# A change to a kernel

A Trainium2 kernel in Tile for eight cores. Each change is traced through the code before it is run; then its result is given, and at the end why.

## The inputs

From the reference program:

~~~python
D_MODEL = 1024
BATCH = 1
SEQ = 1024
DEPTH = 1
PLE_DIM = 256
D_CONF = D_MODEL // 2
D_SC = D_MODEL // 2
N_GROUPS_CONF = 8
N_GROUPS_SC = 8
CONF_KERNEL = 31
SC_KERNEL = 3
FFN_KERNEL = 3
D_FF = 2816
EPS = 1e-6
W_IN_COLS = 2 * D_CONF + 3 * D_SC + 2 * D_MODEL
GRID_W = 64
CTX_LEN = 256
D_MIX = D_MODEL
D_ATTN = D_MIX // 2
D_POOL = D_MIX - D_ATTN
MLA_HEADS = 4
QK_NOPE_DIM = 128
QK_ROPE_DIM = 64
QK_HEAD_DIM = QK_NOPE_DIM + QK_ROPE_DIM
V_HEAD_DIM = D_ATTN // MLA_HEADS
Q_LORA_RANK = 256
KV_LORA_RANK = 128
ROPE_AXIS_DIM = QK_ROPE_DIM // 2
ROPE_BASE = 10000.0
POOL_WINDOWS = (2, 4, 8, 16)
POOL_GROUPS = len(POOL_WINDOWS)
POOL_GROUP_DIM = D_POOL // POOL_GROUPS
Q_BLOCK = 128
NORM_EPS = 1e-6
OFF_CQ = 0
OFF_CKV = OFF_CQ + Q_LORA_RANK
OFF_KR = OFF_CKV + KV_LORA_RANK
OFF_GA = OFF_KR + QK_ROPE_DIM
OFF_PIN = OFF_GA + D_ATTN
OFF_GP = OFF_PIN + D_POOL
D_IN_PROJ = OFF_GP + D_POOL
_drawn_inputs = setup_float32
def setup_float32(seed=0):
    out = dict(first_inputs(seed))
    for name, value in second_inputs(seed + 1).items():
        if name != "x":
            out[name + "_2"] = value
    return out
def setup_float32(seed=0):
    import zlib
    import numpy as np
    out = dict(_drawn_inputs(seed))
    spreads = {}
    factors = {'b_gate': 8.0,
     'conv_a_b': 4.79,
     'ln_a_g': 3.21,
     'ln_a_b': 8.0,
     'conv_f_b': 6.214,
     'g_ple': 7.987,
     'ctx_2': 8.0,
     'c_ctx_2': 8.0,
     'b_mod_2': 5.488,
     'norm_g_2': 3.107,
     'q_lora_g_2': 8.0,
     'w_uq_2': 4.478,
     'kv_lora_g_2': 8.0,
     'q_norm_g_2': 8.0,
     'k_norm_g_2': 8.0,
     'pool_scale_2': 4.412}
    for name, (base, spread) in spreads.items():
        noise = np.random.default_rng([zlib.crc32(name.encode()), seed]).standard_normal(out[name].shape)
        drawn = base * np.exp(spread * noise) if base else spread * noise
        out[name] = __import__('jax').numpy.asarray(drawn.astype(out[name].dtype))
    for name, factor in factors.items():
        out[name] = (out[name] * factor).astype(out[name].dtype)
    return out
def setup_inputs():
    return {k: jnp.asarray(v).astype(jnp.bfloat16) for k, v in setup_float32(0).items()}
~~~

## The kernel

This version passes the check below. Parts that the changes do not touch are left out, as marked.

~~~python
import numpy as np
from concourse import mybir, bass
from concourse.replica_groups import PhysicalAddress, get_dma_mask_from_physical, logical_to_physical_core_id
BF = mybir.dt.bfloat16
FP = mybir.dt.float32
HF = mybir.dt.float16
I32 = mybir.dt.int32
ACT = mybir.ActivationFunctionType
OP = mybir.AluOpType
AX = mybir.AxisListType
EPS = 1e-6
ALL8 = ("core_a", "core_b", "hbm")
GROUPS = [list(range(8))]
FS = 352
def input_shard_spec():
    return {
        "p": (None, None, ALL8, None),
        "ctx_2": (None, ALL8, None),
        "w_mod_2": (None, None, ALL8),
        "w_down": (None, ALL8, None),
        "conv_f_w": (None, None, ALL8),
        "conv_f_b": (None, ALL8),
    }
# ... lines 24 to 46 left out
def _rot():
    m = np.zeros((128, 128), np.float16)
    for b in (0, 64):
        for h in (0, 32):
            for i in range(16):
                m[b + h + 16 + i, b + h + i] = -1.0
                m[b + h + i, b + h + 16 + i] = 1.0
    return m
def kernel(tc, ins, outs):
    nc = tc.nc
    pid = nc.partition_id()
    tab_d = nc.inline_tensor(_tables(), name="tables")
    rot_d = nc.inline_tensor(_rot(), name="rotm")
    with tc.sbuf_pool(name="sb", bufs=1) as sb, tc.sbuf_pool(name="wp", bufs=11) as wp:
        _body(tc, nc, pid, tab_d, rot_d, sb, wp, ins, outs)
def _body(tc, nc, pid, tab_d, rot_d, sb, wp, ins, outs):
    V, S, G, T = nc.vector, nc.scalar, nc.gpsimd, nc.tensor
    cur = {"p": sb}
    E = mybir.EngineType
    order = tc.manual_schedule(engines={E.Activation, E.Pool, E.SP})
    order.__enter__()
    def st(shape, dt, name):
        return cur["p"].tile(shape, dt, name=name)
    def bcast(ap, n):
        return ap.unsqueeze(2).to_broadcast([ap.shape[0], ap.shape[1], n])
    def midb(ap, k):
        return ap.unsqueeze(1).to_broadcast([ap.shape[0], k, ap.shape[1]])
    def kview(ap, cols):
        return ap.rearrange("(k p) n -> p k n", p=128)[:, :, cols]
    W = {}
    def preload(name):
        S.preload_act_table_set(name)
    TANH, LNEXP, GELU = "exp_and_others", "natural_log_exp_and_others", "gelu_apprx_tanh_and_others"
    t = wp.tile([128, 4096], BF, name="w_in512", tag="w")
    W["in512"] = t[:].rearrange("p (k n) -> p k n", k=8)
    S.dma_start(out=W["in512"][:, 0:4, :], in_=kview(ins["w_in"][0], slice(512, 1024))[:, 0:4, :])
# ... lines 83 to 89 left out
    ident = st([128, 128], BF, "ident")
    ident16 = st([128, 128], HF, "ident16")
    G.affine_select(out=ident[:], in_=ones[:], pattern=[[1, 128]], compare_op=OP.is_equal, fill=0.0, base=0,
                    channel_multiplier=-1)
    V.tensor_copy(ident16[:], ident[:])
    ident2 = st([128, 128], BF, "ident2")
    V.tensor_scalar(ident2[:], ident[:], 2.0, None, OP.mult)
    epsc = st([128, 4], FP, "epsc")
    V.memset(epsc[:, 3:4], 192 * EPS * EPS)
    V.memset(epsc[:, 0:1], EPS)
    V.memset(epsc[:, 1:2], EPS * EPS)
    V.memset(epsc[:, 2:3], 192 * EPS)
    def onesc(v, name):
        t = st([128, 128], BF, name)
        V.memset(t[:], v)
        return t
    o1024, o512, o256, o128, ohalf = (onesc(v, "o%d" % i) for i, v in
                                      enumerate((1.0 / 1024, 1.0 / 512, 1.0 / 256, 1.0 / 128, 0.5)))
# ... lines 108 to 112 left out
    def wload(key, src, k, n):
        t = wp.tile([128, 4096], BF, name="w_" + key, tag="w")
        v = t[:, 0 : k * n].rearrange("p (k n) -> p k n", k=k)
        nc.sync.dma_start(out=v, in_=src)
        W[key] = v
    rows = {t: 0 for t in "ABCD"}
    def vec(t, key, ap):
        n = ap.shape[0]
        r = rows[t]
        nc.sync.dma_start(out=pvs_[t][r : r + n, 0 : ap.shape[1]], in_=ap)
        col[key] = (t, r)
        rows[t] = r + n
        assert rows[t] <= 128, rows
    def vrow(t, key, ap):
        vec(t, key, ap.rearrange("(r c) -> r c", c=128))
    def flatw(key):
        return ins[key][0].rearrange("k (t c) -> (k t) c", c=128)
    s1g = tc.sbuf_pool(name="s1", bufs=1)
    s1 = s1g.__enter__()
    x = ins["x"][0]
    tab = st([128, 1025], FP, "tab")
    tv = tab_d[:, :, :]
    ctxr = st([32, 1024], BF, "ctxr")
# ... lines 136 to 142 left out
    nc.sync.dma_start(out=W["in512"][:, 4:8, :], in_=kview(ins["w_in"][0], slice(512, 1024))[:, 4:8, :])
    nc.sync.dma_start(out=tab[:, 0:1], in_=tv[bass.ds(pid, 1), :, 0:1].rearrange("a p f -> (a p) f"))
    vrow("A", "g_mix", ins["g_mix"][0])
    w_in = ins["w_in"][0]
    def win(c0):
        wload("in%d" % c0, kview(w_in, slice(c0, c0 + 512)), 8, 512)
# ... lines 149 to 175 left out
    win(3072)
    for key, src in (("gq", "q_norm_g_2"), ("gk", "k_norm_g_2")):
        g = ins[src]
        vec("C", key, g[:, 0:128])
        r = rows["C"]
        nc.sync.dma_start(out=pvs_["C"][r : r + 1, 64:128], in_=g[:, 128:192])
        vec("C", key + "2", g[:, 128:192])
        if key == "gq":
            win(4096)
    wload("bout", ins["w_b_out"][0].rearrange("(k p) n -> p k n", p=128), 4, 1024)
# ... lines 186 to 188 left out
    mod_w = wp.tile([128, 4096], BF, name="mod_w", tag="w")[:, 0:3072].rearrange("p (k n) -> p k n", k=8)
# ... lines 190 to 193 left out
    for i in range(2):
        t = wp.tile([128, 4096], BF, name="w_up%d" % i, tag="w")
        wu = t[:, 0 : 8 * FS].rearrange("p (k h n) -> p k h n", k=4, h=2)
        for h in range(2):
            nc.sync.dma_start(out=wu[:, :, h, :], in_=w_up[:, 4 * i : 4 * i + 4, h, bass.ds(pid * FS, FS)])
        W["up%d" % i] = wu
    psg, ssg = tc.psum_pool(name="ps", bufs=6), tc.psum_pool(name="pss", bufs=2)
    psp, pss = psg.__enter__(), ssg.__enter__()
    def pt(n, w, dt=FP):
        t = psp.tile([128, 512], FP, name="mm", tag="mm")
        v = t[:] if dt == FP else t[:].bitcast(dt)
        return v[:, 0 : n * w].rearrange("p (n w) -> p n w", n=n)
    def stat(w, n=1):
        t = pss.tile([128, 512], FP, name="st", tag="st")
        return t[:, 0:w] if n == 1 else t[:, 0 : n * w].rearrange("p (n w) -> p n w", n=n)
    def mm(out, pairs):
        n = len(pairs)
        for i, (a, b) in enumerate(pairs):
            T.matmul(out, a, b, start=(i == 0), stop=(i == n - 1))
    def zmm(key, mt, out, rhs, K=8):
        w = W[key]
        mm(out, [(w[:, k, mt * 128 : mt * 128 + 128], rhs(k)) for k in range(K)])
    def rsqrt(out, in_, eps, scale=None):
        rws, n = out.shape[0], out.shape[1]
        v, y2 = (sb.tile([128, 130], FP, name="nt%d" % i, tag="nt%d" % i, bufs=2)[0:rws, 0:n] for i in range(2))
        if scale is None:
            V.tensor_scalar(v, in_, eps, None, OP.add)
        else:
            V.tensor_scalar(v, in_, scale, eps, OP.mult, OP.add)
        V.tensor_scalar(y2.bitcast(I32), v.bitcast(I32), 1, None, OP.logical_shift_right)
        V.tensor_scalar(out.bitcast(I32), y2.bitcast(I32), -1.0, 1597463007.0, OP.mult, OP.add)
        for _ in range(2):
# ... lines 226 to 228 left out
    def lnexp(out, in_, bias):
        sh = list(out.shape)
        t = sb.tile([128, 512], FP, name="lnt", tag="lnt", bufs=2)[0 : sh[0], 0 : int(np.prod(sh[1:]))]
        if len(sh) == 3:
            t = t.rearrange("p (a b) -> p a b", a=sh[1])
        S.activation(t, in_, ACT.Ln, bias=bias)
        S.activation(out, t, ACT.Exp, scale=-0.5)
    pvT = {t: sb.tile([128, 128], FP, name="pvT" + t) for t in "ABCD"}
    def pv_ready(t):
        ps = pt(1, 128, BF)[:, 0, :]
        T.transpose(ps, pvs_[t][:], ident[:])
        V.tensor_copy(pvT[t][:], ps)
    def pcol(key, i=0, n=1):
        t, r = col[key]
        return pvT[t][:, r + i : r + i + n]
    ssx = st([128, 2], FP, "ssx")
    V.memset(ssx[:], 1.0)
# ... lines 246 to 249 left out
    lx = st([128, 2], FP, "lx")
    S.activation(lx[:], ssx[:], ACT.Ln, scale=1.0 / 1024, bias=epsc[:, 0:1])
    S.activation(rx[:], lx[:], ACT.Exp, scale=-0.5)
    preload(TANH)
    dm = st([128, 128], HF, "dm")
    V.tensor_scalar(dm[:], ident16[:], rx[:, 0:1], None, OP.mult)
    dh = st([32, 32], HF, "dh")
    V.tensor_scalar(dh[:], ident16[0:32, 0:32], rx[0:32, 1:2], tab[0:32, 0:1], OP.mult, OP.mult)
    hT = st([128, 8, 160], HF, "hT")
    xT = st([128, 8, 128], BF, "xT")
    pv_ready("A")
    for g in range(4):
        ps = pt(2, 160)
        for i in range(2):
            k = 2 * g + i
            T.matmul(ps[:, i, 0:32], x_halo[:, k * 128 : k * 128 + 128], dh[:], start=(i == 0), stop=False)
            T.matmul(ps[:, i, 32:160], x_main[:, k * 128 : k * 128 + 128], dm[:], start=False, stop=(i == 1))
        if g == 3:
            for i in range(2):
                S.activation(hT[:, 6 + i, :], ps[:, i, :], ACT.Copy, scale=pcol("g_mix", 6 + i))
        else:
            V.tensor_tensor(hT[:, 2 * g : 2 * g + 2, :], ps, bcast(pcol("g_mix", 2 * g, 2), 160), OP.mult)
    pv_ready("B")
    big0 = sb.tile([128, 16384], BF, name="big0", tag="big")
    da = big0[:, 0 : 31 * 512].rearrange("p (t c w) -> p t c w", t=31, c=4)
    for ct in range(4):
        G.affine_select(out=da[:, :, ct, :], in_=bcast(pvT["B"][:, ct : ct + 121 : 4], 128),
                        pattern=[[0, 31], [1, 128]], compare_op=OP.is_equal, fill=0.0, base=0, channel_multiplier=-1)
    db = st([128, 12, 128], BF, "db")
    G.affine_select(out=db[:], in_=bcast(pcol("conv_b_w", 0, 12), 128), pattern=[[0, 12], [1, 128]],
                    compare_op=OP.is_equal, fill=0.0, base=0, channel_multiplier=-1)
    pv_ready("D")
    lng_h = sb.tile([128, 8], FP, name="lng_h")
    V.tensor_scalar(lng_h[:, 0:4], pcol("ln_a_g", 0, 4), 0.5, None, OP.mult)
    V.tensor_scalar(lng_h[:, 4:8], pcol("ln_a_b", 0, 4), 0.5, None, OP.mult)
    tg = st([128, 4, 158], HF, "tg")
    a = st([128, 4, 158], HF, "a")
    for g in range(2):
        ps = pt(2, 158)
        for i in range(2):
            zmm("in512", 2 * g + i, ps[:, i, :], lambda k: hT[:, k, 2:160])
        S.activation(tg[:, 2 * g : 2 * g + 2, :], ps, ACT.Tanh, scale=0.5)
    for g in range(2):
        ps = pt(2, 158)
        for i in range(2):
            zmm("in0", 2 * g + i, ps[:, i, :], lambda k: hT[:, k, 2:160])
        V.scalar_tensor_tensor(a[:, 2 * g : 2 * g + 2, :], tg[:, 2 * g : 2 * g + 2, :], 1.0, ps, OP.add, OP.mult)
    ps = pt(8, 128, BF)
    for k in range(8):
        T.transpose(ps[:, k, :], x_main[:, k * 128 : k * 128 + 128], ident[:])
    S.copy(xT[:], ps)
    scc = st([128, 4, 130], HF, "scc")
    cv = st([128, 4, 130], HF, "cv")
    scb = st([128, 4, 128], HF, "scb")
    for g in range(2):
        ps = pt(2, 130)
        for i in range(2):
            zmm("in1536", 2 * g + i, ps[:, i, :], lambda k: hT[:, k, 30:160])
        S.copy(scc[:, 2 * g : 2 * g + 2, :], ps)
    c = st([128, 4, 128], FP, "c")
    c16 = st([128, 4, 128], HF, "c16")
    def conva(g):
        ps = pt(2, 128)
        for i in range(2):
            ct = 2 * g + i
            r = col["conv_a_b"][1] + ct
            for k in range(31):
                T.matmul(ps[:, i, :], da[:, k, ct, :], a[:, ct, k : k + 128], start=(i == 0 and k == 0), stop=False)
            T.matmul(ps[:, i, :], pvs_["D"][:], ident2[:, r : r + 1].to_broadcast([128, 128]), start=False, stop=(i == 1))
        S.activation(c[:, 2 * g : 2 * g + 2, :], ps, ACT.Copy, scale=0.5)
        V.tensor_copy(c16[:, 2 * g : 2 * g + 2, :], c[:, 2 * g : 2 * g + 2, :])
    conva(0)
    for g in range(2):
        ps = pt(2, 130)
# ... lines 324 to 327 left out
    ps = pt(4, 128)
# ... lines 329 to 332 left out
    ps = pt(4, 128)
# ... lines 334 to 338 left out
    def gates(off, half, dst):
        ps = pt(4, 128)
        w = W["in%d" % (2560 + off + 512 * half)]
        for mt in range(4):
            r = col["b_gate"][1] + off // 128 + half * 4 + mt
            for k in range(8):
                T.matmul(ps[:, mt, :], w[:, k, mt * 128 : mt * 128 + 128], hT[:, k, 32:160],
                         start=(mt == 0 and k == 0), stop=False)
            T.matmul(ps[:, mt, :], pvs_["D"][:], ident[:, r : r + 1].to_broadcast([128, 128]), start=False, stop=(mt == 3))
        S.activation(dst[:, 4 * half : 4 * half + 4, :], ps, ACT.Tanh, scale=0.5)
# ... lines 349 to 388 left out
        pa = pt(4, 128)
# ... lines 390 to 399 left out
    x1 = sb.tile([128, 8, 128], FP, name="x1", tag="x13")
# ... lines 401 to 404 left out
    big1 = sb.tile([128, 2, 2, 8, 512], HF, name="big1", tag="big")
    h2g = big1[:, 0]
    rsg = st([128, 1024], FP, name="rsg")
    ss = stat(128)
# ... lines 409 to 411 left out
    with tc.collective(replica_groups=GROUPS, shared_outs=[h2g, rsg[:], modg[:]], sems=4) as cx:
        ps = pt(3, 2)
# ... lines 414 to 417 left out
        ps = pt(8, 32)
# ... lines 419 to 436 left out
        for g in range(2):
            cx.wait_inc(cx.sems[g], inc, acquire=[h2g[:, g]])
        cx.wait_inc(cx.sems[2], inc2, acquire=[rsg[:]])
        cx.wait_inc(cx.sems[3], inc3, acquire=[modg[:]])
    preload(GELU)
    s1g.__exit__(None, None, None)
# ... lines 443 to 445 left out
    dn = wp.tile([128, 4096], BF, name="w_dn", tag="w")[:, 0:3072].rearrange("p (k n) -> p k n", k=3)
# ... lines 447 to 457 left out
    t = wp.tile([128, 4096], BF, name="w2a", tag="w")
# ... lines 459 to 462 left out
    t = wp.tile([128, 4096], BF, name="wsm", tag="w")
# ... lines 464 to 472 left out
    mod = sb.tile([128, 24, 2], FP, name="mod")
    scg = sb.tile([128, 8, 2], FP, name="scg")
    hh = st([128, 8, 128], HF, "hh")
# ... lines 476 to 491 left out
    MW = (128, 128, 96)
    def up_mm(ps, mt, h, c, ks):
        w = MW[mt]
        for k in ks:
            T.matmul(ps[0:w, :], W["up%d" % (k // 4)][:, k % 4, h, 128 * mt : 128 * mt + w],
                     h2g[:, k // 4, 4 * c : 4 * c + 4, (k % 4) * 128 : (k % 4) * 128 + 128],
                     start=(k == 0), stop=(k == 7))
    def cfw(k, mt):
        return pcol("cfw%d" % k, mt) if mt < 2 else pcol("cfwt", k)
    def gate_copy(pg, pv, mt, c):
        w = MW[mt]
        o = 512 * c
        V.tensor_tensor(gs[0:w, mt, 2 + o : 514 + o], pg[0:w, :], rsg[0:w, o : o + 512], OP.mult)
        vc = s2.tile([128, 512], HF, name="vc", tag="vc", bufs=2)
        vs = s2.tile([128, 512], HF, name="vs", tag="vs", bufs=2)
        S.copy(vc[0:w, :], pv[0:w, :])
        G.tensor_tensor(vs[0:w, :], vc[0:w, :], rsg[0:w, o : o + 512], OP.mult)
        return vs
    def gate_tail(vs, mt, c):
        w = MW[mt]
        o = 512 * c
        fg = s2.tile([128, 512], FP, name="fg", tag="fg", bufs=2)
        ge = s2.tile([128, 512], HF, name="ge", tag="ge", bufs=2)
        b = pcol("cfb", mt) if mt < 2 else pcol("cfb2")
        V.tensor_scalar(fg[0:w, :], gs[0:w, mt, o : o + 512], cfw(0, mt)[0:w], b[0:w], OP.mult, OP.add)
        for k in (1, 2):
            V.scalar_tensor_tensor(fg[0:w, :], gs[0:w, mt, o + k : o + k + 512], cfw(k, mt)[0:w], fg[0:w, :],
                                   OP.mult, OP.add)
        S.activation(ge[0:w, :], fg[0:w, :], ACT.Gelu_apprx_tanh)
        V.tensor_tensor(ff[0:w, mt, o : o + 512], ge[0:w, :], vs[0:w, :], OP.mult)
    def bank():
        return pt(1, 512)[:, 0, :]
    def modulation():
# ... lines 525 to 534 left out
        for g in range(2):
            ps = pt(4, 128)
            for i in range(4):
                dg = s2.tile([128, 128], HF, name="dg", tag="dg", bufs=2)
# ... lines 539 to 572 left out
    PC = ((0, 4), (4, 2), (6, 2))
    def piece(h, p):
        m0, n = PC[p]
        v = big1[:, h].rearrange("p a r f -> p (a r f)")[:, 1024 * m0 : 1024 * (m0 + n)]
        return v.rearrange("p (r f) -> p r f", r=8)
    part = [piece(0, p) for p in range(3)]
    red = [piece(1, p) for p in range(3)]
    with tc.collective(replica_groups=GROUPS, shared_outs=red, sems=3) as cx:
# ... lines 581 to 597 left out
        for p in range(3):
            cx.wait_inc(cx.sems[p], inc, acquire=[red[p]])
    for key, c0 in (("ga", 448), ("gp", 1472)):
        t = wp.tile([128, 4096], BF, name="w_" + key, tag="w")
# ... lines 602 to 607 left out
    def warm(n):
        ps = pt(1, 512)[:, 0, :]
        for _ in range(n):
            T.matmul(ps, ident[:], W["pin"][:, 0, :], start=True, stop=True)
    cur["p"] = sb
    pvs = s2.tile([128, 8, 128], HF, name="pvs")
    pT = s2.tile([128, 2, 128], BF, name="pT")
    x2 = s2.tile([128, 8, 128], FP, name="x2")
    x2p = s2.tile([128, 8, 128], FP, name="x2p")
    tp = ff[:].rearrange("p a b -> p (a b)").bitcast(FP)[:, 0:1024].rearrange("p (a b) -> p a b", a=8)
    th = h2
    def ple():
        ps = pt(2, 128, BF)
        for k in range(2):
            T.transpose(ps[:, k, :], pr[:, k * 128 : k * 128 + 128], ident[:])
        S.copy(pT[:], ps)
        for g in range(2):
            ps = pt(4, 128)
            for i in range(4):
                zmm("ple", 4 * g + i, ps[:, i, :], lambda k: pT[:, k, :], K=2)
            S.activation(pvs[:, 4 * g : 4 * g + 4, :], ps, ACT.Copy, scale=0.5)
    ple()
    preload(LNEXP)
    ss = stat(128)
    pgb = [pt(4, 128), pt(4, 128)]
    def pg(b, k0, k1):
        for k in range(k0, k1):
            for i in range(4):
                T.matmul(pgb[b][:, i, :], W["pg%d" % b][:, k, 128 * i : 128 * i + 128], xg[:, k, :],
                         start=(k == 4 and i == 0), stop=(k == 7 and i == 3))
# ... lines 638 to 644 left out
        ps = pt(n, 128)
# ... lines 646 to 659 left out
    for k in range(8):
        T.matmul(ss, o1024[:], sqt[:, k, :], start=(k == 0), stop=(k == 7))
    pg(0, 6, 8)
    pg(1, 0, 4)
    pg(1, 6, 8)
    wqt = lambda k, i: wq[:, k, 128 * i : 128 * i + 128]
    ce = pt(1, 68)[:, 0, :]
    for i in range(2):
        mm(ce[:, 33 * i : 33 * i + 33], [(wqt(k, 2 + i), hhc[:, k, :]) for k in range(8)])
    for i in range(2):
        mm(ce[:, 66 + i : 67 + i], [(wqt(k, i), hhc[:, k, 32:33]) for k in range(8)])
    lnexp(rsf[:], ss, epsc[:, 0:1])
    preload(TANH)
    x3 = sb.tile([128, 8, 128], FP, name="x3", tag="x13")
    for g in range(2):
        es = slice(4 * g, 4 * g + 4)
        V.tensor_tensor(tp[:, es, :], pgb[g], midb(rsf[:], 4), OP.mult)
        S.activation(th[:, es, :], tp[:, es, :], ACT.Tanh, scale=0.5)
    preload(LNEXP)
    V.tensor_copy(cbs[:], ce)
# ... lines 680 to 682 left out
    for g in range(2):
# ... lines 684 to 686 left out
        if g == 0:
            G.tensor_tensor(sqt[:, es, :], x3[:, es, :], x3[:, es, :], OP.mult)
        else:
            S.activation(sqt[:, es, :], x3[:, es, :], ACT.Square)
        V.tensor_tensor(xg[:, es, :], x3[:, es, :], bcast(gfs[:, es], 128), OP.mult)
    warm(9)
    ss2 = stat(128)
    cqps, kkps = pt(2, 128), pt(2, 128)
    def latents(k0, k1):
        for b, ps in ((1, kkps), (0, cqps)):
            for k in range(k0, k1):
                for i in range(2):
                    T.matmul(ps[:, i, :], wqt(k, 2 * b + i), xg[:, k, :], start=(k == 0 and i == 0),
                             stop=(k == 7 and i == 1))
# ... lines 701 to 704 left out
    warm(2)
    lnexp(rsf[:], ss2, epsc[:, 1:2])
    V.memset(qrr[:], 0.0)
    V.memset(edg[:, 0:1, :], 0.0)
    V.memset(edg[:, 9:10, :], 0.0)
    s2g.__exit__(None, None, None)
    s3g = tc.sbuf_pool(name="s3", bufs=1, reuse_waits="tile")
    s3 = s3g.__enter__()
    cur["p"] = s3
    ckv = st([128, 160], HF, "ckv")
    ckb = st([128, 160], HF, "ckb")
    cq2 = st([128, 2, 128], HF, "cq2")
    cqa = st([128, 8, 32], HF, "cqa")
    rcv = st([128, 8, 32], HF, "rcv")
    GB = [st([128, 480], HF, "GB%d" % g) for g in range(2)]
    big2 = sb.tile([128, 16384], HF, name="big2", tag="big")
    def cut(o, *dims):
        v = big2[:, o : o + int(np.prod(dims))]
        return v if len(dims) == 1 else v.rearrange("p (a b) -> p a b", a=dims[0])
    ed = st([128, 64], HF, "ed")
    KVp = [cut(3840 * g, 8, 480) for g in range(2)]
    KVc = cut(7680, 8, 160)
    def zpin(i):
        zmm("pin", i, upin[:, i, :], lambda k: hh[:, k, :])
    def hhx(g):
        es = slice(4 * g, 4 * g + 4)
        G.tensor_tensor(hh[:, es, :], xg[:, es, :], midb(rsf[:], 4), OP.mult)
        G.tensor_tensor(hh[:, es, :], hh[:, es, :], bcast(mod[:, es, 0], 128), OP.add)
    V.tensor_tensor(kk0[:, :, 0:128], kkps, midb(rsf[:], 2), OP.mult)
    V.tensor_tensor(cq2[:], cqps, midb(rsf[:], 2), OP.mult)
    for k in range(2):
        V.tensor_scalar(cqa[:, :, 16 * k : 16 * k + 16], cq2[:, k, :].rearrange("p (s i) -> p s i", s=8),
                        bqv[:, k : k + 1], None, OP.add)
    sq_ckv = st([128, 160], BF, "sq_ckv")
    S.activation(sq_ckv[:], kk0[:, 0, :], ACT.Square, bias=cbs[:, 32:33])
    ss = stat(160)
    mm(ss, [(o128[:], sq_ckv[:])])
    warm(2)
    rckv = st([128, 160], FP, "rckv")
    lnexp(rckv[:], ss, epsc[:, 0:1])
    krs = st([128, 160], BF, "krs")
    S.activation(krs[:], kk0[:, 1, :], ACT.Square, bias=cbs[:, 65:66])
    kr16 = st([128, 160], HF, "kr16")
    V.tensor_scalar(kr16[:], kk0[:, 1, :], cbs[:, 65:66], gk2[:, 1:2], OP.add, OP.mult)
    V.tensor_scalar(ckb[:], kk0[:, 0, :], cbs[:, 32:33], pcol("kv_lora_g_2"), OP.add, OP.mult)
    ps_rot = pt(1, 128)[:, 0, :]
    mm(ps_rot, [(rotm, kr16[:, 0:128])])
    krt = st([128, 128], FP, "krt")
    V.tensor_tensor(krt[:], kr16[:, 0:128], tab[:, 1:129], OP.mult)
    V.tensor_tensor(ckv[:], ckb[:], rckv[:], OP.mult)
    krr = st([128, 160], FP, "krr")
    V.tensor_tensor(krr[:, 0:128], ps_rot, tab[:, 129:257], OP.mult)
    V.tensor_copy(krr[:, 128:160], kr16[:, 128:160])
    V.tensor_tensor(krr[:, 0:128], krr[:, 0:128], krt[:], OP.add)
# ... lines 759 to 761 left out
    for g in range(2):
        ps = pt(2, 160)
        for i in range(2):
            h = 2 * g + i
            mm(ps[:, i, :], [(wukv[:, 256 * h : 256 * h + 128], ckv[:])])
        kps.append(ps)
        S.activation(ksq[:, 2 * g : 2 * g + 2, :], ps, ACT.Square)
    rk = [st([128, 2, 160], FP, "rk%d" % g) for g in range(2)]
    def kstat(g):
        ss = stat(160, 2)
        T.matmul(ss, ohalf[:], midb(krs[:], 2), start=True, stop=False)
        T.matmul(ss, ones[:], ksq[:, 2 * g : 2 * g + 2, :], start=False, stop=True)
        lnexp(rk[g][:], ss, epsc[:, 2:3])
    def kout(g):
        V.scalar_tensor_tensor(GB[g][:].rearrange("p (h w) -> p h w", h=3)[:, 0:3:2, :], kps[g], gk2[:, 0:1], rk[g][:],
                               OP.mult, OP.mult)
        for j in range(2):
            sl = slice(64 * j, 64 * j + 64)
            V.tensor_tensor(GB[g][sl, 160:320], krr[sl, :], rk[g][sl, j, :], OP.mult)
    qn_ps = pt(4, 128)
    qr_ps = pt(2, 128)
    with tc.collective(replica_groups=GROUPS, shared_outs=[rcv[:], KVp[0], KVp[1], KVc], sems=5) as cx:
        def send(i, dst, src, **kw):
            return cx.remote_dma_broadcast_einops(dst, src, remote_sem=cx.sems[i], **(kw or dict(repeat="R p f -> S p R f")))
        hhx(0)
        i0 = send(0, rcv[:], cqa[:], rearrange="R p S f -> S p R f")
        hhx(1)
        cx.wait_inc(cx.sems[0], i0, acquire=[rcv[:]])
        cqv = [rcv[:, :, 16 * k : 16 * k + 16].rearrange("p n i -> p i n") for k in range(2)]
        sqc = st([128, 2, 128], BF, "sqc")
        for k in range(2):
            S.activation(sqc[:, k, :].rearrange("p (i n) -> p i n", n=8), cqv[k], ACT.Square)
        sqs = st([128, 128], BF, "sqs")
        V.tensor_tensor(sqs[:], sqc[:, 0, :], sqc[:, 1, :], OP.add)
        kstat(0)
        kout(0)
        i1 = send(1, KVp[0][:, :, 0:320], GB[0][:, 0:320])
        i1 = send(2, KVp[0][:, :, 320:480], GB[0][:, 320:480])
        for h in range(4):
            mm(qn_ps[:, h, :].rearrange("p (i n) -> p i n", n=8),
               [(wuqg[:, k, 192 * h : 192 * h + 128], cqv[k]) for k in range(2)])
        for h in range(4):
            sl = slice(64 * (h % 2), 64 * (h % 2) + 64)
            mm(qr_ps[sl, h // 2, :].rearrange("p (i n) -> p i n", n=8),
               [(wuqg[:, k, 192 * h + 128 : 192 * h + 192], cqv[k]) for k in range(2)])
        qsq = st([128, 6, 128], BF, "qsq")
        S.activation(qsq[:, 0:4, :], qn_ps, ACT.Square)
        S.activation(qsq[:, 4:6, :], qr_ps, ACT.Square)
        kstat(1)
        kout(1)
        i1 = send(3, KVp[1], GB[1][:])
        i5 = send(4, KVc, ckv[:])
        qr16 = st([128, 256], HF, "qr16")
        V.tensor_scalar(qr16[:].rearrange("p (n w) -> p n w", n=2), qr_ps, pcol("gq2"), None, OP.mult)
        ss = stat(128, 4)
        T.matmul(ss, oce[:], midb(sqs[:], 4), start=True, stop=False)
        T.matmul(ss.rearrange("p n w -> p (n w)"), ones[:], qsq[:, 0:4, :].rearrange("p n w -> p (n w)"), start=False, stop=False)
        for h in range(4):
            T.matmul(ss[:, h, :], omask[:, h % 2, :], qsq[:, 4 + h // 2, :], start=False, stop=(h == 3))
        ps_rot = pt(2, 128)
        mm(ps_rot.rearrange("p n w -> p (n w)"), [(rotm, qr16[:])])
        ss1 = stat(128)
        mm(ss1, [(o1024[:], sqt[:, k, :]) for k in range(8)])
        rq = st([128, 4, 128], FP, "rq")
        lnexp(rq[:], ss, epsc[:, 3:4])
        l3 = st([128, 128], FP, "l3")
        S.activation(l3[:], ss1, ACT.Ln, bias=epsc[:, 0:1])
        S.activation(rs3[:], l3[:], ACT.Exp, scale=-0.5)
        preload(TANH)
        qrt = st([128, 2, 128], FP, "qrt")
        qro = st([128, 2, 128], FP, "qro")
        V.tensor_tensor(qrt[:], qr16[:].rearrange("p (n w) -> p n w", n=2), midb(tab[:, 257:385], 2), OP.mult)
        V.tensor_tensor(qro[:], ps_rot, midb(tab[:, 385:513], 2), OP.mult)
        V.tensor_tensor(qro[:], qro[:], qrt[:], OP.add)
        qn = st([128, 4, 128], HF, "qn")
        V.scalar_tensor_tensor(qn[:], qn_ps, pcol("gq"), rq[:], OP.mult, OP.mult)
        for j in range(2):
            sl = slice(64 * j, 64 * j + 64)
            V.tensor_tensor(qrr[sl, j:4:2, :], qro[sl], rq[sl, j:4:2, :], OP.mult)
        cx.wait_inc(cx.sems[1], i1, acquire=[KVp[0][:, :, 0:320]])
        cx.wait_inc(cx.sems[2], i1, acquire=[KVp[0][:, :, 320:480]])
        cx.wait_inc(cx.sems[3], i1, acquire=[KVp[1]])
        cx.wait_inc(cx.sems[4], i5, acquire=[KVc])
    sga = st([128, 4, 128], FP, "sga")
    sgp = st([128, 4, 128], FP, "sgp")
    x4 = h2
    G.tensor_tensor(xg[:], x3[:], bcast(pcol("g_final", 0, 8), 128), OP.mult)
    G.tensor_tensor(x4[:], xg[:], midb(rs3[:], 8), OP.mult)
    br = st([128, 8, 128], HF, "br")
    ckc = st([128, 8, 32], HF, "ckc")
    G.tensor_copy(ckc[:], KVc[:, :, 128:160])
    cT = st([128, 10, 128], HF, "cT")
    U = st([128, 4, 144], FP, "U")
    edv = ed[:].rearrange("p (g e) -> p g e", g=4)
    pl16 = st([128, 4, 128], HF, "pl16")
    def pool_branch():
        eL = edg[:, bass.ds(pid, 1), :].rearrange("p a (g e) -> p (a g) e", g=4)
        eR = edg[:, bass.ds(pid + 2, 1), :].rearrange("p a (g e) -> p (a g) e", g=4)
        G.tensor_copy(U[:, :, 0:8], eL[:, :, 8:16])
        G.tensor_copy(U[:, :, 136:144], eR[:, :, 0:8])
        S1, S2, S3, S4 = (st([128, n, 144], FP, "S%d" % n) for n in (4, 3, 2, 1))
        G.tensor_tensor(S1[:, :, 0:143], U[:, :, 0:143], U[:, :, 1:144], OP.add)
        G.tensor_tensor(S2[:, :, 0:141], S1[:, 1:4, 0:141], S1[:, 1:4, 2:143], OP.add)
        G.tensor_tensor(S3[:, :, 0:137], S2[:, 1:3, 0:137], S2[:, 1:3, 4:141], OP.add)
        G.tensor_tensor(S4[:, :, 0:129], S3[:, 1:2, 0:129], S3[:, 1:2, 8:137], OP.add)
        pl = st([128, 4, 128], FP, "pl")
        rc = tab[:, 513:1025].rearrange("p (g w) -> p g w", g=4)
        for g, Sk in enumerate((S1, S2, S3, S4)):
            o = 8 - (1 << g)
            G.tensor_tensor(pl[:, g, :], Sk[:, 0, o : o + 128], rc[:, g, :], OP.mult)
        G.tensor_tensor(pl16[:], pl[:], U[:, :, 8:136], OP.subtract)
    ssg.__exit__(None, None, None)
    psg.__exit__(None, None, None)
    pshalf = st([128, 4], FP, "pshalf")
    V.tensor_scalar(pshalf[:], pcol("pool_scale_2", 0, 4), 0.5, None, OP.mult)
    yr = xg[:].rearrange("p a b -> p (a b)").bitcast(BF)
    fin = [t[:, 2048 * i : 2048 * i + 2048].rearrange("p (r f) -> p r f", r=8)
           for t in [wp.tile([128, 4096], BF, name="fin%d" % g, tag="w") for g in range(2)] for i in range(2)]
    with tc.psum_pool(name="pa", bufs=2, reuse_waits="tile") as pa:
        Sx = {}
        def scores(h):
            s = Sx[h] = pa.tile([128, 1536], FP, name="Sx", tag="S")
            kv = KVp[h // 2]
            o = 320 * (h % 2)
            for (c0, n) in ((0, 512), (512, 512), (1024, 256)):
                r = c0 // 128
                if n == 512:
                    kn_, kr_ = kv[:, r : r + 4, o : o + 128], kv[:, r : r + 4, 160:288]
                else:
                    kn_, kr_ = kv[:, :, o + 128 : o + 160], kv[:, :, 288:320]
                mm(s[:, c0 : c0 + n], [(qn[:, h, :], kn_), (qrr[:, h, :], kr_)])
        P, sm, mx = {}, {}, {}
        PT0 = st([128, 10, 128], HF, "PT0")[:]
        def rowmax(h):
            mx[h] = s3.tile([128, 1], FP, name="mx", tag="mx", bufs=3)
            V.tensor_reduce(mx[h][:], Sx[h][:, 0:1280], AX.X, OP.max, negate=True)
        def expo(h):
            P[h] = cut(11008 + 1280 * (h % 3), 1280)
            sm[h] = s3.tile([128, 1], FP, name="sm", tag="sm", bufs=3)
            S.activation(P[h], Sx[h][:, 0:1280], ACT.Exp, bias=mx[h][:], accum_out=sm[h][:])
        def norm(h):
            V.reciprocal(sm[h][:], sm[h][:])
            V.tensor_scalar(P[h], P[h], sm[h][:], None, OP.mult)
        def transp(h):
            PT = cut(14848, 10, 128) if h % 2 else PT0
            for g in range(2):
                pq = pa.tile([128, 512], FP, name="pq", tag="q")
                pv_ = pq[:].bitcast(HF)[:, 0:640].rearrange("p (n w) -> p n w", n=5)
                for i in range(5):
                    t = 5 * g + i
                    T.transpose(pv_[:, i, :], P[h][:, t * 128 : t * 128 + 128], ident16[:])
                if g == 0:
                    V.tensor_copy(PT[:, 0:5, :], pv_)
                else:
                    S.copy(PT[:, 5:10, :], pv_)
            return PT
        def outmm(ks, first, last):
            for g in range(2):
                o = fo[:, 512 * g : 512 * g + 512]
                for n, k in enumerate(ks):
                    T.matmul(o, br[:, k, :], wog[g][:, k, :], start=(first and n == 0), stop=(last and n == len(ks) - 1))
                if first:
                    for i in range(4):
                        T.matmul(o[:, 128 * i : 128 * i + 128], x4[:, 4 * g + i, :], ident16[:], start=False, stop=False)
        def values1(h, PT):
            po = pa.tile([128, 512], FP, name="po", tag="q")
            mm(po[:, 0:128], [(cT[:, t, :], PT[:, t, :]) for t in range(10)])
            ol = s3.tile([128, 128], HF, name="ol", tag="ol", bufs=2)
            S.copy(ol[:], po[:, 0:128])
            return ol
        def values2(h, ol):
            po2 = pa.tile([128, 512], FP, name="po2", tag="q")
            mm(po2[:, 0:128], [(wukv[:, 256 * h + 128 : 256 * h + 256], ol[:])])
            V.scalar_tensor_tensor(br[:, h, :], po2[:, 0:128], 0.5, sga[:, h, :], OP.mult, OP.mult)
        def pool_out():
            ps = pa.tile([128, 512], FP, name="pp", tag="q")[:].rearrange("p (n w) -> p n w", n=4)
            for g in range(4):
                mm(ps[:, g, :], [(wpool[:, g, :], pl16[:, g, :])])
            for g in range(4):
                V.scalar_tensor_tensor(br[:, 4 + g, :], ps[:, g, :], pshalf[:, g : g + 1], sgp[:, g, :], OP.mult, OP.mult)
        def rows_of_ckv(g):
            pq = pa.tile([128, 512], FP, name="pc", tag="q")
            pv_ = pq[:].bitcast(HF)[:, 0:640].rearrange("p (n w) -> p n w", n=5)
            for i in range(5):
                t = 5 * g + i
                src = KVc[:, t, 0:128] if t < 8 else ckc[:, 4 * (t - 8) : 4 * (t - 8) + 4, :].rearrange("p r w -> p (r w)")
                T.transpose(pv_[:, i, :], src, ident16[:])
            V.tensor_copy(cT[:, 5 * g : 5 * g + 5, :], pv_)
        scores(0)
        rowmax(0)
        scores(1)
        ga_ps = pa.tile([128, 512], FP, name="ga", tag="q")[:].rearrange("p (n w) -> p n w", n=4)
        for i in range(4):
            zmm("ga", i, ga_ps[:, i, :], lambda k: hh[:, k, :])
        expo(0)
        rowmax(1)
        upin = pa.tile([128, 512], FP, name="upin", tag="q")[:].rearrange("p (n w) -> p n w", n=4)
        for i in range(4):
            zpin(i)
        norm(0)
        V.tensor_copy(edv[:, :, 0:8], upin[:, :, 0:8])
        V.tensor_copy(edv[:, :, 8:16], upin[:, :, 120:128])
        expo(1)
        S.activation(sga[:], ga_ps, ACT.Tanh, scale=0.5)
        V.scalar_tensor_tensor(sga[:], sga[:], 1.0, ga_ps, OP.add, OP.mult)
        S.copy(U[:, :, 8:136], upin)
        with tc.collective(replica_groups=GROUPS, shared_outs=[edg[:, 1:9, :]], sems=1) as cx:
            inc = cx.remote_dma_broadcast_einops(edg[:, 1:9, :], ed[:], remote_sem=cx.sems[0], repeat="R p f -> S p R f")
            cx.wait_inc(cx.sems[0], inc, acquire=[edg[:, 1:9, :]])
        pool_branch()
        for q in range(4):
            G.memset(fin[q], 0.0)
        rows_of_ckv(0)
        rows_of_ckv(1)
        PT = transp(0)
        norm(1)
        scores(2)
        rowmax(2)
        PT1 = transp(1)
        ol = values1(0, PT)
        expo(2)
        scores(3)
        values2(0, ol)
        rowmax(3)
        ol1 = values1(1, PT1)
        norm(2)
        gp_ps = pa.tile([128, 512], FP, name="gp", tag="q")[:].rearrange("p (n w) -> p n w", n=4)
        for i in range(4):
            zmm("gp", i, gp_ps[:, i, :], lambda k: hh[:, k, :])
        expo(3)
        S.activation(sgp[:], gp_ps, ACT.Tanh, scale=0.5)
        values2(1, ol1)
        PT = transp(2)
        V.scalar_tensor_tensor(sgp[:], sgp[:], 1.0, gp_ps, OP.add, OP.mult)
        norm(3)
        ol = values1(2, PT)
        pool_out()
        PT = transp(3)
        values2(2, ol)
        fo = pa.tile([128, 1536], FP, name="fo", tag="S")
        outmm((0, 1, 4, 5, 6, 7), True, False)
        ol = values1(3, PT)
        outmm((2,), False, False)
        values2(3, ol)
        outmm((3,), False, True)
        for q in range(4):
            src, dst = fo[:, 256 * q : 256 * q + 256], yr[:, 256 * q : 256 * q + 256]
            if q % 2 == 0:
                V.tensor_copy(dst, src)
            else:
                S.copy(dst, src)
        with tc.collective(replica_groups=GROUPS, shared_outs=fin, sems=4) as cx:
            for arm in tc.SwitchCoreId([E.Pool]):
                me = arm.logical % 8
# ... lines 1016 to 1018 left out
                for q in range(4):
                    cx.remote_dma(fin[q][:, me], yr[:, 256 * q : 256 * q + 256], remote_sem=cx.sems[q], pid=to.pnc,
                                  routing_id=to.rid, dma_engine_mask=masks[me])
                if me == 0:
                    for q in range(4):
                        cx.wait_inc(cx.sems[q], sum(m_.bit_count() for m_ in masks), acquire=[fin[q]])
        for q in range(4):
            nc.sync.dma_start(out=outs[0][0].rearrange("(r p) n -> p r n", p=128)[:, :, 256 * q : 256 * q + 256],
                              in_=fin[q])
    s3g.__exit__(None, None, None)
    order.__exit__(None, None, None)
~~~

## The check

Each version is built for the chip and then run in the instruction-level simulator with its race detector on. The run must end, and the outputs must be finite and agree with the reference within bounds. A version can fail by a data race, a semaphore race, a deadlock, NaN or inf, wrong values, a read of memory that it has not written, or a refusal by the build. The simulator fills memory that was never written with NaN and refuses most reads of bytes that still belong to an earlier tile. Tile gives a tile its slot at its first write; tiles of one tag take their slots in the order in which the code first writes them, while other ready work may be reordered; a deadlock over slots is found when the kernel is built. The race detector takes semaphore waits and drains, with what follows from them, as order. Queue order serves between TensorE's matmuls and transposes, except in the row-tile case below; on another engine it does not order a compute instruction's write after an earlier compute instruction's read, whatever the distance. It also counts as data races, when nothing orders them, two engines on one PSUM bank and 32-partition quadrant, reads included; two matmuls from different row tiles of one tiling mode into one bank and quadrant; and two Pool instructions in which different Q7 cores both read or both write the same 16 partitions, the cores being counted from each operand's start partition. A wait on an engine's compute instruction covers its earlier compute instructions. Most reads of SBUF or PSUM bytes last written under another tensor's name are refused, padding included.

## Change 1, to the kernel above

~~~diff
--- before.py
+++ after.py
@@ -785,6 +785,7 @@
             return cx.remote_dma_broadcast_einops(dst, src, remote_sem=cx.sems[i], **(kw or dict(repeat="R p f -> S p R f")))
         hhx(0)
         i0 = send(0, rcv[:], cqa[:], rearrange="R p S f -> S p R f")
+        i5 = send(4, KVc, ckv[:])
         hhx(1)
         cx.wait_inc(cx.sems[0], i0, acquire=[rcv[:]])
         cqv = [rcv[:, :, 16 * k : 16 * k + 16].rearrange("p n i -> p i n") for k in range(2)]
@@ -807,12 +808,15 @@
         qsq = st([128, 6, 128], BF, "qsq")
         S.activation(qsq[:, 0:4, :], qn_ps, ACT.Square)
         S.activation(qsq[:, 4:6, :], qr_ps, ACT.Square)
+        qr16 = st([128, 256], HF, "qr16")
+        V.tensor_scalar(qr16[:].rearrange("p (n w) -> p n w", n=2), qr_ps, pcol("gq2"), None, OP.mult)
+        qrt = st([128, 2, 128], FP, "qrt")
+        qro = st([128, 2, 128], FP, "qro")
+        V.tensor_tensor(qrt[:], qr16[:].rearrange("p (n w) -> p n w", n=2), midb(tab[:, 257:385], 2), OP.mult)
         kstat(1)
         kout(1)
         i1 = send(3, KVp[1], GB[1][:])
-        i5 = send(4, KVc, ckv[:])
-        qr16 = st([128, 256], HF, "qr16")
-        V.tensor_scalar(qr16[:].rearrange("p (n w) -> p n w", n=2), qr_ps, pcol("gq2"), None, OP.mult)
+        cx.wait_inc(cx.sems[4], i5, acquire=[KVc])
         ss = stat(128, 4)
         T.matmul(ss, oce[:], midb(sqs[:], 4), start=True, stop=False)
         T.matmul(ss.rearrange("p n w -> p (n w)"), ones[:], qsq[:, 0:4, :].rearrange("p n w -> p (n w)"), start=False, stop=False)
@@ -820,6 +824,18 @@
             T.matmul(ss[:, h, :], omask[:, h % 2, :], qsq[:, 4 + h // 2, :], start=False, stop=(h == 3))
         ps_rot = pt(2, 128)
         mm(ps_rot.rearrange("p n w -> p (n w)"), [(rotm, qr16[:])])
+        ckc = st([128, 8, 32], HF, "ckc")
+        G.tensor_copy(ckc[:], KVc[:, :, 128:160])
+        cT = st([128, 10, 128], HF, "cT")
+        cT_ps = [pt(5, 128, HF) for _ in range(2)]
+        for g in range(2):
+            for i in range(5):
+                t = 5 * g + i
+                src = KVc[:, t, 0:128] if t < 8 else ckc[:, 4 * (t - 8) : 4 * (t - 8) + 4, :].rearrange("p r w -> p (r w)")
+                T.transpose(cT_ps[g][:, i, :], src, ident16[:])
+        ga_ps = pt(4, 128)
+        for i in range(4):
+            zmm("ga", i, ga_ps[:, i, :], lambda k: hh[:, k, :])
         ss1 = stat(128)
         mm(ss1, [(o1024[:], sqt[:, k, :]) for k in range(8)])
         rq = st([128, 4, 128], FP, "rq")
@@ -827,30 +843,25 @@
         l3 = st([128, 128], FP, "l3")
         S.activation(l3[:], ss1, ACT.Ln, bias=epsc[:, 0:1])
         S.activation(rs3[:], l3[:], ACT.Exp, scale=-0.5)
+        S.copy(cT[:, 0:5, :], cT_ps[0])
+        S.copy(cT[:, 5:10, :], cT_ps[1])
         preload(TANH)
-        qrt = st([128, 2, 128], FP, "qrt")
-        qro = st([128, 2, 128], FP, "qro")
-        V.tensor_tensor(qrt[:], qr16[:].rearrange("p (n w) -> p n w", n=2), midb(tab[:, 257:385], 2), OP.mult)
+        qn = st([128, 4, 128], HF, "qn")
+        V.scalar_tensor_tensor(qn[:], qn_ps, pcol("gq"), rq[:], OP.mult, OP.mult)
         V.tensor_tensor(qro[:], ps_rot, midb(tab[:, 385:513], 2), OP.mult)
         V.tensor_tensor(qro[:], qro[:], qrt[:], OP.add)
-        qn = st([128, 4, 128], HF, "qn")
-        V.scalar_tensor_tensor(qn[:], qn_ps, pcol("gq"), rq[:], OP.mult, OP.mult)
         for j in range(2):
             sl = slice(64 * j, 64 * j + 64)
             V.tensor_tensor(qrr[sl, j:4:2, :], qro[sl], rq[sl, j:4:2, :], OP.mult)
         cx.wait_inc(cx.sems[1], i1, acquire=[KVp[0][:, :, 0:320]])
         cx.wait_inc(cx.sems[2], i1, acquire=[KVp[0][:, :, 320:480]])
         cx.wait_inc(cx.sems[3], i1, acquire=[KVp[1]])
-        cx.wait_inc(cx.sems[4], i5, acquire=[KVc])
     sga = st([128, 4, 128], FP, "sga")
     sgp = st([128, 4, 128], FP, "sgp")
     x4 = h2
     G.tensor_tensor(xg[:], x3[:], bcast(pcol("g_final", 0, 8), 128), OP.mult)
     G.tensor_tensor(x4[:], xg[:], midb(rs3[:], 8), OP.mult)
     br = st([128, 8, 128], HF, "br")
-    ckc = st([128, 8, 32], HF, "ckc")
-    G.tensor_copy(ckc[:], KVc[:, :, 128:160])
-    cT = st([128, 10, 128], HF, "cT")
     U = st([128, 4, 144], FP, "U")
     edv = ed[:].rearrange("p (g e) -> p g e", g=4)
     pl16 = st([128, 4, 128], HF, "pl16")
@@ -875,8 +886,7 @@
     pshalf = st([128, 4], FP, "pshalf")
     V.tensor_scalar(pshalf[:], pcol("pool_scale_2", 0, 4), 0.5, None, OP.mult)
     yr = xg[:].rearrange("p a b -> p (a b)").bitcast(BF)
-    fin = [t[:, 2048 * i : 2048 * i + 2048].rearrange("p (r f) -> p r f", r=8)
-           for t in [wp.tile([128, 4096], BF, name="fin%d" % g, tag="w") for g in range(2)] for i in range(2)]
+    fin = [cut(2048 * i, 8, 256).bitcast(BF) for i in range(4)]
     with tc.psum_pool(name="pa", bufs=2, reuse_waits="tile") as pa:
         Sx = {}
         def scores(h):
@@ -939,22 +949,13 @@
                 mm(ps[:, g, :], [(wpool[:, g, :], pl16[:, g, :])])
             for g in range(4):
                 V.scalar_tensor_tensor(br[:, 4 + g, :], ps[:, g, :], pshalf[:, g : g + 1], sgp[:, g, :], OP.mult, OP.mult)
-        def rows_of_ckv(g):
-            pq = pa.tile([128, 512], FP, name="pc", tag="q")
-            pv_ = pq[:].bitcast(HF)[:, 0:640].rearrange("p (n w) -> p n w", n=5)
-            for i in range(5):
-                t = 5 * g + i
-                src = KVc[:, t, 0:128] if t < 8 else ckc[:, 4 * (t - 8) : 4 * (t - 8) + 4, :].rearrange("p r w -> p (r w)")
-                T.transpose(pv_[:, i, :], src, ident16[:])
-            V.tensor_copy(cT[:, 5 * g : 5 * g + 5, :], pv_)
         scores(0)
         rowmax(0)
         scores(1)
-        ga_ps = pa.tile([128, 512], FP, name="ga", tag="q")[:].rearrange("p (n w) -> p n w", n=4)
-        for i in range(4):
-            zmm("ga", i, ga_ps[:, i, :], lambda k: hh[:, k, :])
+        S.activation(sga[:], ga_ps, ACT.Tanh, scale=0.5)
         expo(0)
         rowmax(1)
+        V.scalar_tensor_tensor(sga[:], sga[:], 1.0, ga_ps, OP.add, OP.mult)
         upin = pa.tile([128, 512], FP, name="upin", tag="q")[:].rearrange("p (n w) -> p n w", n=4)
         for i in range(4):
             zpin(i)
@@ -962,48 +963,42 @@
         V.tensor_copy(edv[:, :, 0:8], upin[:, :, 0:8])
         V.tensor_copy(edv[:, :, 8:16], upin[:, :, 120:128])
         expo(1)
-        S.activation(sga[:], ga_ps, ACT.Tanh, scale=0.5)
-        V.scalar_tensor_tensor(sga[:], sga[:], 1.0, ga_ps, OP.add, OP.mult)
         S.copy(U[:, :, 8:136], upin)
         with tc.collective(replica_groups=GROUPS, shared_outs=[edg[:, 1:9, :]], sems=1) as cx:
             inc = cx.remote_dma_broadcast_einops(edg[:, 1:9, :], ed[:], remote_sem=cx.sems[0], repeat="R p f -> S p R f")
             cx.wait_inc(cx.sems[0], inc, acquire=[edg[:, 1:9, :]])
         pool_branch()
-        for q in range(4):
-            G.memset(fin[q], 0.0)
-        rows_of_ckv(0)
-        rows_of_ckv(1)
-        PT = transp(0)
+        scores(2)
         norm(1)
-        scores(2)
+        PT_0 = transp(0)
         rowmax(2)
-        PT1 = transp(1)
-        ol = values1(0, PT)
+        scores(3)
+        PT_1 = transp(1)
+        rowmax(3)
         expo(2)
-        scores(3)
-        values2(0, ol)
-        rowmax(3)
-        ol1 = values1(1, PT1)
-        norm(2)
-        gp_ps = pa.tile([128, 512], FP, name="gp", tag="q")[:].rearrange("p (n w) -> p n w", n=4)
+        ol0 = values1(0, PT_0)
+        gp_ps = pa.tile([128, 1536], FP, name="gp", tag="S")[:, 0:512].rearrange("p (n w) -> p n w", n=4)
         for i in range(4):
             zmm("gp", i, gp_ps[:, i, :], lambda k: hh[:, k, :])
+        norm(2)
         expo(3)
+        values2(0, ol0)
+        ol1 = values1(1, PT_1)
         S.activation(sgp[:], gp_ps, ACT.Tanh, scale=0.5)
+        PT_2 = transp(2)
+        norm(3)
         values2(1, ol1)
-        PT = transp(2)
         V.scalar_tensor_tensor(sgp[:], sgp[:], 1.0, gp_ps, OP.add, OP.mult)
-        norm(3)
-        ol = values1(2, PT)
+        PT_3 = transp(3)
+        ol2 = values1(2, PT_2)
+        fo = pa.tile([128, 1536], FP, name="fo", tag="S")
+        outmm((0, 1), True, False)
+        values2(2, ol2)
+        ol3 = values1(3, PT_3)
         pool_out()
-        PT = transp(3)
-        values2(2, ol)
-        fo = pa.tile([128, 1536], FP, name="fo", tag="S")
-        outmm((0, 1, 4, 5, 6, 7), True, False)
-        ol = values1(3, PT)
         outmm((2,), False, False)
-        values2(3, ol)
-        outmm((3,), False, True)
+        values2(3, ol3)
+        outmm((4, 5, 6, 7, 3), False, True)
         for q in range(4):
             src, dst = fo[:, 256 * q : 256 * q + 256], yr[:, 256 * q : 256 * q + 256]
             if q % 2 == 0:
~~~

### Trace

1. Hunks in order.
- `i5 = send(4, KVc, ckv[:])` moves up, right after the rcv send. It touches Pool queue order, sems[4] and KVc.
- qr16, qrt and its product move up, and qro is allocated there. `wait_inc(cx.sems[4], i5, ...)` moves up behind send 3.
- ckc, the ten ckv transposes and the ga matmuls move into the collective, on tag "mm" (6 banks).
- ScalarE copies cT. qn goes before qro. The late sems[4] wait and the late ckc/cT go.
- fin becomes four cuts of big2 instead of two "w" tiles, and its memsets go.
- `rows_of_ckv` goes. The sga pair now reads an "mm" tile inside `pa`. The head loop is reordered, gp moves to tag "S", and the outmm key lists change.

2. The early send reads ckv. Its writer is `V.tensor_tensor(ckv[:], ckb[:], rckv[:], OP.mult)`, above the collective, so the bytes have an earlier writer under that name. KVc is in `shared_outs` from entry, so its readiness is declared before any send. sems[4] still has one send and one wait with the value returned as i5, and sems 0 to 3 keep their pairs. No semaphore is shared.

3. Can the earlier sems[4] wait block the cores mutually? Pool order is hhx(0), send 0, send 4, hhx(1), wait 0, sends 1, 2, 3, wait 4, ckc copy, then waits 1 to 3. Every core issues send 4 before any wait, and ckv depends on nothing received in this collective. Send 3 needs kout(1), fed by the local kstat(1). Wait 4 follows all sends, so no cycle forms.

4. Reads of KVc: `G.tensor_copy(ckc[:], KVc[:, :, 128:160])` and the transposes come after `acquire=[KVc]`, inside the collective, the same form in which rcv is read after its own acquire. For t=0..7 the source is `KVc[:, t, 0:128]`. For t=8, 9 it is ckc rows 0:4 and 4:8, 4*32=128 columns. All ten blocks of cT are filled, 0:5 and 5:10.

5. Operand legality. `pt(5, 128, HF)` bitcasts 512 fp32 to 1024 fp16 and takes 640, which is 1280 bytes in a 2 KiB bank. Input, identity and output are all fp16, and each run is 128 long, even. The Trainium skill's PSUM page says 2-byte transposes write aligned pairs in place in that form. ScalarE may read fp16 PSUM. Copy is filler in every activation table set, so standing before `preload(TANH)` does no harm.

6. Slots of "mm". From the rotation matmul on, the sequence is ps_rot, kps0, kps1, qn_ps, qr_ps, the second ps_rot, cT0, cT1, ga. With six slots, cT0 can take ps_rot's (read into krr), cT1 kps0's (freed by kout(0)), ga kps1's (freed by kout(1)). All those readers are earlier in the code and need nothing later. Live together at ga: qn, second ps_rot, cT0, cT1 and ga, with qr already read by qr16. Closed by the count.

7. The ga matmuls read hh, written by hhx(0) and hhx(1), both above in the code. W["ga"] is loaded before. The four `zmm` groups run one after the other in the bank, each complete before the next start flag clears the bits. Finished data stays, since only bits are cleared.

8. ga_ps is read by `S.activation(sga[:], ga_ps, ...)` and the V product, both after `psg.__exit__` and after scores(0) and scores(1) are written in the code. `pa` takes 2*3 + 2*1 = 8 banks, so some pa tile covers ga's bank. Does that tile overwrite ga before the read? The pool has `reuse_waits="tile"`, and a tile's release depends on all its accessors, which includes these two. If ga's bank falls under Sx 0 or Sx 1, that score write waits for the V product.

9. Would that wait be circular? The Tanh is ahead of expo(0) in the ordered ScalarE stream and needs only the ga matmuls. The V product comes after rowmax(0) and rowmax(1) in the code, and rowmax(1) needs scores(1). By its data the product needs neither rowmax. The waits have no data cycle. What remains is whether the builder accepts a tile access after its pool's exit; no printed line refuses it, nor shows it accepted. This stays the riskiest access.

10. V order qn before qro: qn needs qn_ps and rq; qro needs ps_rot; qrt has its earlier writer. No name is read unwritten.

11. fin: `cut(2048 * i, 8, 256)` covers elements 0 to 8191 of big2: KVp0 0..3839, KVp1 3840..7679, KVc 7680..8959 in part. P lies at 11008..14847 and odd PT at 14848..16127, clear of it. May a peer write fin while core 0 still scores? fin is in `shared_outs`, so readiness depends on earlier accesses of those bytes. scores(3) and the ckv transposes are long before in the code.

12. Without the memsets, what do cores other than 0 read from fin? Elements 0..8191 are all written by the KV sends (0:320, 320:480, KVp1, KVc), so nothing is unwritten. A finite fp16 pattern reaches at most 0x7BFF, which as bf16 is a finite number. Those cores' outputs were zeros before, and such outputs cannot match the reference as a full result, so core 0's copy is the one compared, unless the results were summed. The output specification is not printed, and no printed line sums. On core 0 every fin[q][:, me] is overwritten and waited for.

13. Tag "S" order: Sx0, Sx1, Sx2, Sx3, gp, fo. Sx2 needs expo(0); Sx3 needs expo(1); gp needs expo(2); fo needs expo(3) or sgp's product. ScalarE order is expo(1), U, PT_0 half, PT_1 half, expo(2), ol0, expo(3), ol1, Tanh of gp, PT_2. Each needs only earlier things: PT_1 needs norm(1); expo(2) needs rowmax(2).

14. Tag "q": upin, two per transp, po, po2, pp, two slots. Each is evacuated before two later ones are needed: transp(0) follows upin, whose readers are the edv copies and U copy. values1(0) waits for transp(1)'s first copy. Nothing is held long now that ga and gp are elsewhere.

15. Rotating buffers: P[3] reuses P[0] at 11008 after transp(0); mx and sm have three buffers and head 3 needs expo(0) and norm(0). PT_2 reuses PT0 after values1(0); PT_3 reuses 14848 after values1(1). ol2 follows values2(0), ol3 follows values2(1).

16. outmm calls: (0, 1) with start and the x4 identity terms, (2,), then (4, 5, 6, 7, 3) with stop. All eight keys once. br 0 and 1 come from values2(0) and (1), 4 to 7 from pool_out above the last call, 3 from values2(3). Each g has its own bank, with one start.

17. Weighing. No printed race, cycle or unwritten read is found. The riskiest access is ga_ps after `psg.__exit__`, covered by `reuse_waits="tile"` with release after all accessors; fin over KV is second, covered by `shared_outs=fin`. The forecast is a pass, with real doubt on the closed pool.

Verdict before the run: it passes the check (chance of passing: 62 in 100).

### Result

The version deadlocked.

~~~text
concourse.bass_interp.DeadlockException: Deadlock detected!
Core 0, ins I-1917, BassTilePoolBoundary (release boundary of pool ps) from kernel.py::885 deadlocked waiting for instruction I-1945, InstTensorScalarPtr from kernel.py::958 to complete in instruction I-1917
Core 0, ins I-1917, BassTilePoolBoundary (release boundary of pool ps) from kernel.py::885 deadlocked waiting for instruction I-4822, BassTileRelease from test.py::544 to start in instruction I-1917
Core 0, ins I-1920, BassTilePoolBoundary (alloc boundary of pool pa) from kernel.py::890 deadlocked waiting for instruction I-1917, BassTilePoolBoundary (release boundary of pool ps) from kernel.py::885 to start in instruction I-1920
Core 0, ins I-1925, InstMatmult from kernel.py::212 deadlocked waiting for instruction I-1920, BassTilePoolBoundary (alloc boundary of pool pa) from kernel.py::890 to complete in instruction I-1925
Core 0, ins I-1926, InstMatmult from kernel.py::212 deadlocked waiting for instruction I-1920, BassTilePoolBoundary (alloc boundary of pool pa) from kernel.py::890 to complete in instruction I-1926
Core 0, ins I-1926, InstMatmult from kernel.py::212 deadlocked waiting for instruction I-1925, InstMatmult from kernel.py::212 to start in instruction I-1926
Core 0, ins I-1927, InstMatmult from kernel.py::212 deadlocked waiting for instruction I-1926, InstMatmult from kernel.py::212 to start in instruction I-1927
Core 0, ins I-1928, InstMatmult from kernel.py::212 deadlocked waiting for instruction I-192
~~~

## Trying a fix

Steps 8 and 9 let `ga_ps`, a tile of pool `ps`, be read inside `pa`. The message refutes that: the release boundary of `ps` (I-1917, line 885) waits for I-1945, the vector product at line 958. The alloc boundary of `pa` (I-1920, line 890) waits for I-1917, and the matmuls I-1925 and I-1926 of line 212, by the code `scores(0)`, wait for I-1920. The message is cut before the closing link; likely it is the vector queue, where the product stands behind `rowmax(0)` and `rowmax(1)`, which need those scores. `reuse_waits="tile"` on `pa` does not free the boundary of `ps`. The change set this off by leaving the `sga` pair in the head loop. A repair can finish both reads before `psg.__exit__`; moving them there keeps the early `ga` matmuls.

~~~diff
--- before.py
+++ after.py
@@ -859,4 +859,6 @@
     sga = st([128, 4, 128], FP, "sga")
     sgp = st([128, 4, 128], FP, "sgp")
+    S.activation(sga[:], ga_ps, ACT.Tanh, scale=0.5)
+    V.scalar_tensor_tensor(sga[:], sga[:], 1.0, ga_ps, OP.add, OP.mult)
     x4 = h2
     G.tensor_tensor(xg[:], x3[:], bcast(pcol("g_final", 0, 8), 128), OP.mult)
@@ -953,8 +955,6 @@
         rowmax(0)
         scores(1)
-        S.activation(sga[:], ga_ps, ACT.Tanh, scale=0.5)
         expo(0)
         rowmax(1)
-        V.scalar_tensor_tensor(sga[:], sga[:], 1.0, ga_ps, OP.add, OP.mult)
         upin = pa.tile([128, 512], FP, name="upin", tag="q")[:].rearrange("p (n w) -> p n w", n=4)
         for i in range(4):
~~~

Both readers of `ga_ps` now precede the exit of `ps` and need only the `ga` matmuls, so its release no longer depends on scores in `pa`. Tanh still follows `preload(TANH)`, and no tile or bank is added. No other printed access to a `ps` or `pss` tile follows the exits. The remaining risk lies in what the deadlock hid: `fin` over the key buffers without memsets, whose leftovers on cores 1 to 7 matter if outputs are combined, and the reordered slots of `pa`. Chance of passing: 73 in 100.

The patched version passed the check.

The run confirms that with both readers of `ga_ps` ahead of the exits the boundaries complete, and that `fin` without memsets passes here. It does not settle the leg that the first try calls likely; the patched version was not run on a chip. The patch cures the fault and keeps the early `ga` matmuls. It gives up the place of the `sga` pair among the scores in `pa`.

## Why change 1 failed

The deciding rule is about whole pools. The release of `ps` waits for every access to its tiles, and the allocation of `pa`, which takes the same banks, waits for that release. A reader placed inside `pa` can therefore hold up every matmul there, whichever bank its tile has. Before the change `ga_ps` came from `pa` and was read there, so no access to a `ps` tile crossed the exit.

On a chip. The build stops while the instructions are being ordered, so no program exists and nothing reaches a chip.

The trace in hindsight. Steps 8 and 9 went wrong. Step 8 reached the place but leaned on `reuse_waits="tile"`. That argument stands on `pa`; it does not free the release boundary of `ps`. So "If ga's bank falls under Sx 0 or Sx 1" was the wrong test. Step 9 looked only at data and engine order, left the boundary instructions out, and put the remaining doubt down to whether the builder accepts the access. The printed `psg.__exit__` above two readers of a `ps` tile, with the product written behind both `rowmax` calls on VectorE, was ground to rate a deadlock above a pass, although the closing link is not printed. Step 17 repeated the closure.

Step 3 treats `wait_inc` as Pool work ("Pool order is ... wait 0 ..."). By default it executes nothing; later accesses to the acquired buffer wait. Its conclusion survives.

Step 12's doubt, `fin` without memsets, is settled for this check: the patched version has no memsets on `fin` and passes. The run does not show how the outputs of cores other than 0 are treated.

To carry over. When a change moves a PSUM tile's allocation into an earlier pool, check that its last reader stands before that pool's exit, above all when the next pool takes the same banks. A `reuse_waits` on the later pool does not free the earlier pool's release boundary.
